# A change to a kernel

A Trainium2 kernel in Tile. Each change is traced through the code before it is run; then its result is given, and at the end why.

## The inputs

From the reference program:

~~~python
D_MODEL = 1024
BATCH = 1
SEQ = 512
DEPTH = 1
DEC_BATCH = 8
DEC_SEQ = 8
PAST_LEN = 2048
PAGE_SIZE = 128
D_CONV = D_MODEL
CONV_WIDTH = 3
HEAD_DIM = 64
N_HEADS = D_MODEL // HEAD_DIM
N_KV_HEADS = 4
GROUP = N_HEADS // N_KV_HEADS
WINDOW = 128
BLOCK = WINDOW
D_FF = 2816
Q_WIDTH = N_HEADS * HEAD_DIM
KV_WIDTH = N_KV_HEADS * HEAD_DIM
IN_WIDTH = 3 * D_CONV + Q_WIDTH + 2 * KV_WIDTH + 2 * D_MODEL
RMS_EPS = 1e-6
NEG_INF = -1e30
kernel_name = 'hybrid_conv_swa_sink_convffn_adaln_step'
_drawn_inputs = setup_inputs
def setup_inputs(seed: int = 0) -> dict:
    key = jax.random.key(seed)
    ks = jax.random.split(key, 24)
    f32 = jnp.float32
    def nrm(k, shape, scale=1.0):
        return jax.random.normal(k, shape, f32) * scale
    buf_len = min(WINDOW, PAST_LEN)
    return {
        'x_prompt': nrm(ks[0], (BATCH, SEQ, D_MODEL)),
        'x_sample': nrm(ks[1], (DEC_BATCH, DEC_SEQ, D_MODEL)),
        'c_prompt': nrm(ks[2], (BATCH, D_MODEL)),
        'c_sample': nrm(ks[3], (DEC_BATCH, D_MODEL)),
        'state_conv': nrm(ks[4], (DEPTH, DEC_BATCH, CONV_WIDTH - 1, D_CONV)),
        'cache_k_win': nrm(ks[5], (DEPTH, DEC_BATCH, buf_len, N_KV_HEADS, HEAD_DIM)),
        'cache_v_win': nrm(ks[6], (DEPTH, DEC_BATCH, buf_len, N_KV_HEADS, HEAD_DIM)),
        'state_ffn_conv': nrm(ks[7], (DEPTH, DEC_BATCH, CONV_WIDTH - 1, D_FF)),
        'norm1_g': 1.0 + nrm(ks[8], (DEPTH, D_MODEL), 0.01),
        'norm2_g': 1.0 + nrm(ks[9], (DEPTH, D_MODEL), 0.01),
        'w_ada': nrm(ks[10], (DEPTH, D_MODEL, 6 * D_MODEL), 0.3 * D_MODEL ** -0.5),
        'b_ada': nrm(ks[11], (DEPTH, 6 * D_MODEL), 0.01),
        'w_in': nrm(ks[12], (DEPTH, D_MODEL, IN_WIDTH), D_MODEL ** -0.5),
        'conv_w': nrm(ks[13], (DEPTH, CONV_WIDTH, D_CONV), CONV_WIDTH ** -0.5),
        'w_conv_out': nrm(ks[14], (DEPTH, D_CONV, D_MODEL), D_CONV ** -0.5),
        'attn_sinks': nrm(ks[15], (DEPTH, N_HEADS)),
        'w_attn_out': nrm(ks[16], (DEPTH, Q_WIDTH, D_MODEL), Q_WIDTH ** -0.5),
        'w_mix_out': nrm(ks[17], (DEPTH, D_MODEL, D_MODEL), D_MODEL ** -0.5),
        'w_up': nrm(ks[18], (DEPTH, D_MODEL, 2 * D_FF), D_MODEL ** -0.5),
        'ffn_conv_w': nrm(ks[19], (DEPTH, CONV_WIDTH, D_FF), CONV_WIDTH ** -0.5),
        'w_down': nrm(ks[20], (DEPTH, D_FF, D_MODEL), D_FF ** -0.5),
        'final_g': 1.0 + nrm(ks[21], (D_MODEL,), 0.01),
    }
def setup_inputs(seed=0):
    import zlib
    import numpy as np
    out = dict(_drawn_inputs(seed))
    spreads = {}
    factors = {'norm1_g': 11.233,
     'norm2_g': 180.612,
     'b_ada': 2.934,
     'attn_sinks': 200.0,
     'final_g': 160.653,
     'state_conv': 8.0,
     'state_ffn_conv': 5.763,
     'w_attn_out': 6.271}
    for name, (base, spread) in spreads.items():
        noise = np.random.default_rng([zlib.crc32(name.encode()), seed]).standard_normal(out[name].shape)
        drawn = base * np.exp(spread * noise) if base else spread * noise
        out[name] = __import__('jax').numpy.asarray(drawn.astype(out[name].dtype))
    for name, factor in factors.items():
        out[name] = (out[name] * factor).astype(out[name].dtype)
    return out
~~~

## The kernel

This version passes the check below. Parts that the changes do not touch are left out, as marked.

~~~python
from contextlib import ExitStack
import numpy as np
import concourse.bass as bass
import concourse.tile as tile
from concourse import mybir
from concourse._compat import with_exitstack
from concourse.masks import make_identity
F32 = mybir.dt.float32
F32R = mybir.dt.float32r
AF = mybir.ActivationFunctionType
ALU = mybir.AluOpType
AX = mybir.AxisListType
P = 128
D = 1024
NK = D // P
SEQ = 512
NB = 8
NT = SEQ + 64
GRP = [(0, 256), (256, 576)]
NKV = 4
HD = 64
FF = 2816
NF = FF // P
FCH = [(0, 8), (8, 16), (16, 22)]
# ... lines 25 to 30 stand in the diff
W_BUFS = 4
S_BUFS = 5
HT = NT // 2
NORM2 = 5, 0, 3, 1, 3
WARM = 2, 5
PAIR_LOW = {2: "sums1", 3: "al", 4: "dl", 5: "sums2", 6: "bl"}
PAIR_HIGH = {2: "ah", 3: "dh", 5: "bh", 6: "ch"}
CND, CNS, CIND, CSL, CEND = 0, 256, 768, 772, 776
# ... lines 39 to 51 left out
        at = CNS + q * 2 * P
# ... lines 53 to 61 left out
def step_kernel(ctx: ExitStack, tc: tile.TileContext, ins: dict, outs: list):
# ... lines 63 to 67 left out
    wp = ctx.enter_context(tc.tile_pool(name="wp", bufs=3))
# ... lines 69 to 76 left out
    def slot(s, dt=F32, shape=None):
        return ap_.tile(shape or [P, NT], dt, tag="a", name=nm(s))
    def mmps():
        return pm.tile([P, 1024], F32, tag="mm", name=nm("mm"))
    def aux():
        return pa.tile([P, 512], F32, tag="aux", name=nm("aux"))
    pinned = []
    class InOrder:
        def __init__(self, engine):
            self.engine = engine
        def __getattr__(self, name):
            def call(*args, **kwargs):
                done = getattr(self.engine, name)(*args, **kwargs)
                return tc.keep_in_program_order(done) if self in pinned else done
# ... lines 91 to 94 left out
    pinned += [pe, act, dve, pool]
# ... lines 96 to 100 left out
    def sv(t):
        return t[:, 512:576]
    def b8(t):
        return t.rearrange("p (b t) -> p b t", b=8)
# ... lines 105 to 109 left out
    def split_slot(src, s):
        hi, lo = slot(s + "h", F32R), slot(s + "l", F32R)
        split(hi, lo, src)
        return hi, lo
    def load_w(src, nk):
        raw = wp.tile([P, nk, P], F32, tag="raw", name=nm("raw"), bufs=W_BUFS)
        sync.dma_start(raw, src)
        return raw
    def split_w(raw):
        nk = raw.shape[1]
        hi = wp.tile([P, nk, P], F32R, tag="whi", name=nm("whi"), bufs=S_BUFS)
        lo = wp.tile([P, nk, P], F32R, tag="wlo", name=nm("wlo"), bufs=S_BUFS)
        split(hi, lo, raw)
        return (lambda k: hi[:, k, :]), (lambda k: lo[:, k, :])
    def w_split(raw):
        hi, lo = (wp.tile([P, NK, P], F32R, tag=t, name=nm(t), bufs=S_BUFS) for t in ("whi", "wlo"))
        act.activation(hi, raw, AF.Copy)
        low = lambda: dve.tensor_tensor(out=lo, in0=raw, in1=hi.bitcast(F32), op=ALU.subtract)
        return ((lambda k: hi[:, k, :]), (lambda k: lo[:, k, :])), low
    def w_split_adding(raw):
        hi, lo = (wp.tile([P, NK, P], F32R, tag=t, name=nm(t), bufs=S_BUFS) for t in ("whi", "wlo"))
        act.activation(hi, raw, AF.Copy)
        def low():
            act.activation(lo, raw, AF.Copy, scale=-1.0)
            pool.dma_start(lo, raw, accum_op=ALU.add)
        return ((lambda k: hi[:, k, :]), (lambda k: lo[:, k, :])), low
    def split_w_slots(raw):
        nk = raw.shape[1]
        parts = []
        for k0 in range(0, nk, 4):
            n = min(4, nk - k0)
            hi, lo = slot("wh", F32R, [P, n, P]), slot("wl", F32R, [P, n, P])
            split(hi, lo, raw[:, k0 : k0 + n, :])
            parts.append((hi, lo))
        return (lambda k: parts[k // 4][0][:, k % 4, :]), (lambda k: parts[k // 4][1][:, k % 4, :])
    def weights(src, nk):
        return split_w(load_w(src, nk))
    filler = []
    def fill(gen, rate):
        filler[:] = [gen, rate, 0.0]
    ticks = [0]
    def tick():
        ticks[0] += 1
        if filler:
            filler[2] += filler[1]
            while filler and filler[2] >= 1.0:
                filler[2] -= 1.0
                if next(filler[0], True):
                    filler.clear()
    def drain():
        while filler:
            if next(filler[0], True):
                filler.clear()
# ... lines 163 to 171 left out
    def product(w, xs, order=None):
        ps = mmps()
        for k in order or range(len(xs)):
            kstep(halves(ps), w, xs, k)
            tick()
        return pf(ps)
    def product_g(w, xs, g, bank=None, between=None):
        a = aux() if bank is None else bank
# ... lines 180 to 185 left out
    class PairOperands:
        def __init__(self, x, kp, made, values=None, beside=False):
            self.x, self.kp = (x[kp], x[kp + 4]), kp
            self.r = values and (values[kp], values[kp + 4])
            self.made, self.beside = made, beside
        def sums(self):
            if not self.r:
                self.r = slot("r0"), slot("r1")
                for r, (hi, lo) in zip(self.r, self.x):
                    dve.tensor_tensor(out=r, in0=hi.bitcast(F32), in1=lo.bitcast(F32), op=ALU.add)
            (r0, r1), t = self.r, slot("tw")
            self.t = t
            a, b = slice(0, HT), slice(HT, NT)
            dve.tensor_tensor(out=t[:, a], in0=r0[:, a], in1=r0[:, b], op=ALU.subtract)
            dve.tensor_tensor(out=t[:, b], in0=r1[:, b], in1=t[:, a], op=ALU.add)
            dve.tensor_tensor(out=r0[:, b], in0=r0[:, b], in1=r1[:, b], op=ALU.subtract)
            dve.tensor_tensor(out=r0[:, a], in0=r1[:, a], in1=t[:, b], op=ALU.subtract)
        def high(self):
            made, (h0, l0), (h1, l1) = self.made, *self.x
            self.th, self.tl = slot("th", F32R), slot("tl", F32R)
            act.activation(self.th, self.t, AF.Copy)
            if self.kp % 2 == 0:
                made["n4"] = slot("nh", F32R), slot("nl", F32R)
            a, b = slice(0, HT), slice(HT, NT)
            at = (a, b)[self.kp % 2]
            nh, nl = made["n4"]
            self.nh, self.nl = nh[:, at], nl[:, at]
            self.n3_parts = [y[:, b] for y in (h0, l0)]
            if self.beside:
                if self.kp % 2 == 0:
                    made["n3"] = slot("nh", F32R), slot("nl", F32R)
                self.n3_parts = [y[:, at] for y in made["n3"]]
                act.activation(self.n3_parts[0], self.r[0][:, b], AF.Copy)
            made.setdefault("op", {}).setdefault("n3", []).append(tuple(self.n3_parts))
            act.activation(self.nh, self.r[0][:, a], AF.Copy)
            for name, hi, lo, c in (
                ("x00", h0, l0, a), ("x10", h1, l1, a), ("x11", h1, l1, b),
                ("n1", self.th, self.tl, a), ("t2", self.th, self.tl, b), ("n4", nh, nl, at),
            ):
                made.setdefault("op", {}).setdefault(name, []).append((hi[:, c], lo[:, c]))
        def low(self):
            parts = [(self.tl, self.t, self.th), (self.nl, self.r[0][:, :HT], self.nh)]
            if self.beside:
                parts.append((self.n3_parts[1], self.r[0][:, HT:], self.n3_parts[0]))
            for lo, src, hi in parts:
                dve.tensor_tensor(out=lo, in0=src, in1=hi.bitcast(F32), op=ALU.subtract)
        def n3(self):
            if not self.beside:
                split(*self.n3_parts, self.r[0][:, HT:])
        def all(self):
            self.sums()
            self.high()
            self.low()
            self.n3()
    def pair_weights(ra, rb):
        c0, c1 = slice(0, 4), slice(4, 8)
        w = {}
        def add(out, x, y):
            dve.tensor_tensor(out=out, in0=x, in1=y, op=ALU.add)
        def tiles():
            return [wp.tile([P, NK, P], F32R, tag=t, name=nm(t), bufs=S_BUFS) for t in ("whi", "wlo")]
        def high(name, src, get):
            w[name] = hi, lo = get()
            act.activation(hi, src, AF.Copy)
        def low(name, src):
            hi, lo = w[name]
            dve.tensor_tensor(out=lo, in0=src, in1=hi.bitcast(F32), op=ALU.subtract)
        def s3_slots():
            return slot("wh", F32R, [P, 4, P]), slot("wl", F32R, [P, 4, P])
        def sums1():
            w["raw"] = slot("s3", shape=[P, 4, P])
            add(w["raw"], ra[:, c0], rb[:, c0])
            add(rb[:, c0], rb[:, c0], rb[:, c1])
        def sums2():
            add(ra[:, c0], ra[:, c0], rb[:, c0])
            add(ra[:, c1], ra[:, c1], ra[:, c0])
        def named(n0, n1, name):
            hi, lo = w[name]
            w[n0] = (lambda k: hi[:, k, :]), (lambda k: lo[:, k, :])
            if n1:
                w[n1] = (lambda k: hi[:, k + 4, :]), (lambda k: lo[:, k + 4, :])
        def one(name, src, get, n0, n1):
            return (lambda: (high(name, src(), get), named(n0, n1, name))), (lambda: low(name, src()))
        ah, al = one("A", lambda: ra, tiles, "a0", "a1")
        dh, dl = one("D", lambda: w["raw"], s3_slots, "s3", None)
        bh, bl = one("B", lambda: rb, tiles, "s1", "b1")
        ch, cl = one("C", lambda: ra, tiles, "s2", "s4")
        return w, dict(sums1=sums1, sums2=sums2, ah=ah, al=al, bh=bh, bl=bl, ch=ch, cl=cl, dh=dh, dl=dl)
# ... lines 274 to 281 stand in the diff
            (hi, lo), xs = w[wn], x[xn_]
            for k in range(4):
                xh, xl = xs[k]
                passes = (hi(k), xh), (hi(k), xl), (lo(k), xh)
                for n, (wt, xx) in enumerate(passes):
                    matmul(
                        bank, wt, xx, start=not more and k + n == 0, stop=k + n == 5,
                        skip_group_check=more,
                    )
                tick()
            if at in (1, 3):
                act.copy(p1 if at == 1 else p5, bank)
            elif at == 2:
                dve.tensor_tensor(out=u, in0=Y, in1=p1, op=ALU.subtract)
            elif at == 4:
                out_a0(X)
            elif at == 6:
                dve.tensor_tensor(out=v, in0=Y, in1=p1, op=ALU.subtract)
                out_b0(v, W, ALU.add)
                out_b1(v, p5, ALU.subtract)
            elif at == 7:
                out_a1(Z, u, ALU.subtract)
            if at in steps:
                steps[at]()
        if 0 in steps:
            steps[0]()
        part(1, X, "a0", "x00")
        part(2, Y, "s2", "t2")
        part(3, Z, "s1", "n1")
        part(4, X, "a1", "x10", True)
        part(5, W, "b1", "n4")
        part(6, Y, "s3", "n3", True)
        part(7, Z, "s4", "x11", True)
    def kpm(w, m0, k0=0, nk=NK):
        return w[k0 * P : (k0 + nk) * P, m0 : m0 + P].rearrange("(k p) m -> p k m", p=P)
    w_in = ins["w_in"][0]
# ... lines 318 to 322 left out
    cs = wp.tile([P, NK, P], F32, tag="raw", name="cs", bufs=W_BUFS).rearrange("p k m -> p (k m)")
    nc.vector.memset(cs[:32], 0.0)
    par = cp.tile([88, P], F32, tag="par", name="par")
    pool.dma_start(par[0:48, :], ins["b_ada"].rearrange("o (r c) -> (o r) c", c=P))
    pool.dma_start(par[48:56, :], ins["norm1_g"].rearrange("o (r c) -> (o r) c", c=P))
    pool.dma_start(par[56:64, :], ins["norm2_g"].rearrange("o (r c) -> (o r) c", c=P))
    pool.dma_start(par[64:88, :], ins["conv_w"].rearrange("o a (r c) -> (o a r) c", c=P))
    xs_tok = []
    def x_load(i):
        hv = []
        for hh in range(2):
            t = slot("x", shape=[P, 512])
            cs = slice(hh * 512, hh * 512 + 512)
            if i < 4:
                load(t, ins["x_prompt"][0, i * P : (i + 1) * P, cs])
            else:
                load(t[:64], ins["x_sample"].flatten_outer_dims()[:, cs])
            hv.append(t)
        xs_tok.append(hv)
    x_load(0)
    load(cs[0:1, :], ins["c_prompt"])
    load(cs[1:9, :], ins["c_sample"])
    aw = []
    def ada1_load(j):
        w = [[], []]
        for y in range(4):
            for x in range(2):
                c = x * D + 2 * j * P
                t = slot("ad", shape=[P, 2, 256])
                rows = ins["w_ada"][0, 2 * y * P : 2 * y * P + 2 * P, c : c + 256]
                done = load(t, rows.rearrange("(k p) m -> p k m", p=P))
                w[x].append(t)
        aw.append(w)
        return done
    def wide_load(c, x):
        raw = wp.tile([P, 4, 256], F32, tag="raw", name=nm("raw"), bufs=W_BUFS)
        rows = w_in[x * 512 : x * 512 + 512, c : c + 256]
        load(raw, rows.rearrange("(k p) m -> p k m", p=P))
        return raw
# ... lines 362 to 366 left out
    early_q = wp.tile([P, NK, P], F32, tag="raw", name=nm("raw"), bufs=W_BUFS)
    load(early_q, kpm(w_in, Q0))
    ada1_load(1)
    early.append(wide_load(K0, 1))
# ... lines 371 to 385 left out
    def rows_rsqrt(out, src, n=P):
        dve.tensor_scalar(
            out=out, in0=src, scalar1=1.0 / D, scalar2=EPS, op0=ALU.mult, op1=ALU.add
# ... lines 389 to 397 left out
    def turn_in(i, hh):
        n = P if i < 4 else 64
        a = aux()
# ... lines 401 to 410 left out
    def turn_c():
        a = aux()
# ... lines 413 to 415 left out
        a = aux()
# ... lines 417 to 426 left out
    def spread_group(r, g, rows=(64, P)):
        a = aux()
# ... lines 429 to 435 left out
    def affine(out, sc_blk, g_col, n):
        dve.scalar_tensor_tensor(
# ... lines 438 to 442 left out
            op1=ALU.mult,
# ... lines 444 to 475 left out
    def h_parts(k):
# ... lines 477 to 482 left out
        done = act.activation(sv(hi), sv(t), AF.Copy).ins
# ... lines 484 to 487 left out
        return done, dve.tensor_tensor(out=lo, in0=t, in1=hi.bitcast(F32), op=ALU.subtract).ins
    R = slot("R")
    def row_factors(g):
        c0, c1 = GRP[g]
        act.copy(R[:, c0:c1], spread_group(rs, g, (0, 64)))
    def first_step(js, k):
        xh, xl = h[k]
        parts = [(j, wk[j][n](k), xh) for j in js for n in (0, 1)]
# ... lines 496 to 539 left out
    low = early_high(1, 0)
# ... lines 541 to 584 left out
        for x, (c0, c1) in zip(kps[j], GRP):
# ... lines 586 to 588 left out
    def state_load(src, n):
        parts = []
# ... lines 591 to 597 left out
    with tc.issue_after(last_load.ins):
        raws = []
        for kk in range(2):
            raws.append(wide_load(4352, kk))
    for raw in raws:
# ... lines 603 to 609 left out
    def vt(i):
        return V[i // 2][:, i % 2, :]
    def tok_cols(t, i):
        at = i * P if i < 4 else NT - P
        return t[:, at : at + P]
    for i in range(5):
        ps = aux()
# ... lines 617 to 627 left out
    for i in (3, 4):
        a = aux()
# ... lines 630 to 637 left out
    HALF = (slice(0, 64), slice(64, 128))
# ... lines 639 to 648 left out
    def queries(t, ps=None):
        scale = HD**-0.5 if ps is None else 1.0
        if ps is None:
            ps = product(weights(kpm(w_in, Q0 + t * P), NK), h)
        low = slot("low", F32R, [P, 512])
# ... lines 654 to 657 left out
        for par in range(2):
            q, mine, other = qq[par], HALF[par], HALF[1 - par]
            nc.vector.scalar_tensor_tensor(
                out=low[mine], in0=pv(ps)[mine], scalar=scale, in1=q[mine].bitcast(F32),
                op0=ALU.mult, op1=ALU.subtract,
            )
            nc.gpsimd.dma_start(q[other].bitcast(F32), low[mine].bitcast(F32))
# ... lines 665 to 667 left out
            nc.vector.tensor_scalar(
                out=dst[mine], in0=sv(ps)[mine].rearrange("p (q b t) -> p q b t", q=2, b=4),
                scalar1=scale, scalar2=None, op0=ALU.mult,
# ... lines 671 to 679 left out
    tc.keep_in_program_order(
        nc.gpsimd.dma_start(snk, ins["attn_sinks"][0, :].partition_broadcast(P))
# ... lines 682 to 686 left out
    nc.sync.dma_start(con[:, 0:256], ins["consts"][:, CND : CND + 256])
    nd = con[:, 0:256]
    con2 = slot("con2", shape=[P, 520])
    nc.sync.dma_start(con2, ins["consts"][:, CNS:CEND])
# ... lines 691 to 694 left out
    nc.vector.tensor_scalar(out=nsnk, in0=snk, scalar1=-1.0, scalar2=None, op0=ALU.mult)
    snks = cp.tile([P, 4], F32, tag="snks", name="snks")
    sel = cp.tile([P, 4, 4], F32, tag="sel", name="sel")
    nc.vector.tensor_tensor(
# ... lines 699 to 701 left out
        op=ALU.mult,
    )
    nc.vector.reduce_sum(out=snks, in_=sel, axis=AX.X)
    nsnks = cp.tile([P, 4], F32, tag="nsnks", name="nsnks")
    nc.vector.tensor_scalar(out=nsnks, in0=snks, scalar1=-1.0, scalar2=None, op0=ALU.mult)
    par2 = cp.tile([74, P], F32, tag="par2", name="par2")
    for dst, src in (
        (par2[:66], ins["ffn_conv_w"].rearrange("o a (r c) -> (o a r) c", c=P)),
        (par2[66:], ins["final_g"].rearrange("(r c) -> r c", c=P)),
# ... lines 711 to 714 left out
    def state_in(parts, nm_, n):
        t = cp.tile([P, n, 16], F32, tag=nm_, name=nm_)
        ps = aux()
        for m in range(n):
            c = m % 4 * P
            transpose(ps[:, m * 16 : m * 16 + 16], parts[m // 4][:16, c : c + P], ident[:16, :16])
        nc.scalar.copy(t.rearrange("p m r -> p (m r)"), ps[:, : n * 16])
        return t
    pinned.append(pe)
    ot = [wp.tile([P, 4, NT], F32, tag="oh", name=nm("o"), bufs=2) for _ in range(2)]
    def softmax(s, n, sinks, nsinks, w):
        nmx = sp.tile([P, n], F32, tag="nmx", name=nm("nmx"))
        for x in range(n // 2):
            nc.vector.tensor_reduce(
                out=nmx[:, 2 * x : 2 * x + 2], in_=s[x][:, :, :w], axis=AX.X, op=ALU.max, negate=True
# ... lines 730 to 742 left out
        for x in range(n):
            nc.vector.tensor_scalar(
                out=s[x // 2][:, x % 2, :w], in0=s[x // 2][:, x % 2, :w],
                scalar1=den[:, x : x + 1], scalar2=None, op0=ALU.mult,
            )
    caches = {}
    def cache_load(q):
        caches[q] = []
        for x in (2 * q, 2 * q + 1):
            for src in ("cache_k_win", "cache_v_win"):
                t = slot("cKV", shape=[P, 2, 256])
                nc.sync.dma_start(
                    t, ins[src][0, 2 * x : 2 * x + 2].rearrange("b w h d -> w b (h d)")
                )
                caches[q].append(t)
    def decode_scores(q, s, cV):
        kTc = []
        for raw, v in (caches[q][:2], caches[q][2:]):
            cV.append(v)
            a = aux()
            for b in range(2):
                for j in range(2):
                    at = (b * 2 + j) * P
                    transpose(a[:, at : at + P], raw[:, b, j * P : j * P + P], ident)
            t = slot("kTc", shape=[P, 2, 2, P])
            nc.scalar.copy(t.rearrange("p b j w -> p (b j w)"), a)
            kTc.append(t)
            yield False
        s += [slot("s", shape=[P, 2, 256]) for _ in range(2)]
        S = [aux() for _ in range(2)]
        for j in range(2):
# ... lines 774 to 783 left out
            for hf in range(2):
                matmul(
                    S[hf][:, at + P : at + 2 * P], lhs[HALF[hf]], tok_cols(kT[j][HALF[hf]], 4),
                    start=True, stop=True,
                )
            for hf in range(2):
                hd = 2 * j + hf
                nc.vector.scalar_tensor_tensor(
# ... lines 792 to 798 stand in the diff
        pt = []
        for kt in range(2):
            a = aux()
            for hd in range(4):
                transpose(
                    a[:, hd * P : hd * P + P], s[hd // 2][:, hd % 2, kt * P : kt * P + P], ident
                )
# ... lines 806 to 824 stand in the diff
                src = src[:, 2 * j + hf]
                dst = ot[j][:, 2 * hf : 2 * hf + 2, c]
                nc.scalar.copy(
                    dst[HALF[hf]].rearrange("p g (b t) -> p g b t", b=4), src[:, hf]
                )
                nc.scalar.copy(
# ... lines 831 to 837 stand in the diff
    def prompt_scores(hd, i, ss):
        w = 256 if i else P
        k0 = (i - 1) * P if i else 0
        ss += [slot("s", shape=[P, 2, 256]) for _ in range(2)]
        kh, kl = (x[:, k0 : k0 + 256] for x in KS[hd])
        for x in range(2):
            S = aux()
            for e in range(2):
# ... lines 846 to 849 left out
            for e in range(2):
                nc.vector.scalar_tensor_tensor(
                    out=ss[x][:, e, :w], in0=nd[:, 256 - w : 256],
                    scalar=2.0 ** (-8.0 * (4 * hd + 2 * x + e + 1) / 16),
                    in1=S[:, e * 256 : e * 256 + w], op0=ALU.mult, op1=ALU.add,
                )
    def prompt_turn(hd, i, ss):
        pts = []
        for kt in range(2 if i else 1):
            a = aux()
# ... lines 860 to 865 left out
            t = slot("pt", shape=[P, 512])
            nc.scalar.copy(t, a)
            pts.append(t)
        return pts
    def prompt_values(hd, i, pts):
        nkt = len(pts)
        O = aux()
        for n in range(2 * nkt):
            kt, par = n // 2, n % 2
            done = nc.tensor.matmul(
                O[HALF[par], :256],
                vt(i - nkt + 1 + kt)[:, hd * 64 : hd * 64 + 64],
# ... lines 878 to 880 left out
            if n:
                tc.keep_in_program_order(done)
        nc.scalar.copy(
            ot[hd // 2][:, 2 * (hd % 2) : 2 * (hd % 2) + 2, i * P : i * P + P],
            O[:, :256].rearrange("p (g c) -> p g c", g=2),
        )
    def attention():
        scored = turned = None
        for n in range(18):
# ... lines 890 to 892 left out
            if arg:
                yield from prompt_ready(*arg)
# ... lines 895 to 900 left out
            yield False
            if arg:
                h4 = slice(4 * arg[0], 4 * arg[0] + 4)
                softmax(scored[2], 4, snk[:, h4], nsnk[:, h4], 256 if arg[1] else P)
            yield False
        filler[1] = 0.5
        waiting = None
        for n in range(3):
            s, more = [], []
            if n < 2:
                yield from decode_scores(n, s, more)
            if waiting is not None:
                yield from waiting
# ... lines 914 to 919 left out
    def b10(t):
        return t[:, 514:594].rearrange("p (b e) -> p b e", b=8)
    def conv(u, w0, w1, w2, st):
        nc.gpsimd.tensor_copy(out=b10(u)[:, :, 0:2], in_=st.rearrange("p (b e) -> p b e", b=8))
# ... lines 924 to 927 left out
    def conv_taps(y, u, w1, w2):
        for at, w in ((1, w1), (2, w2)):
            dve.scalar_tensor_tensor(
                out=y[:, :592], in0=u[:, at : at + 592], scalar=w, in1=y[:, :592],
                op0=ALU.mult, op1=ALU.add,
            )
    def conv_times(ps, y):
        t = slot("cy")
        dve.tensor_tensor(out=pv(t), in0=pv(ps), in1=pv(y), op=ALU.mult)
        dve.tensor_tensor(out=b8(sv(t)), in0=b8(sv(ps)), in1=b10(y)[:, :, 0:8], op=ALU.mult)
        return t
    def keep_state(u, m):
        nc.gpsimd.tensor_copy(out=sto[:, m, 0:2], in_=u[:, 512:514])
        nc.gpsimd.tensor_copy(
            out=sto[:, m, 2:18].rearrange("p (b e) -> p b e", b=8), in_=b10(u)[:, :, 8:10]
        )
    def state_out(n, dst_p, dst_s):
        for m0 in range(0, n, 4):
            c = min(4, n - m0)
            a = aux()
# ... lines 948 to 951 left out
            cs = slice(m0 * P, (m0 + c) * P)
            nc.gpsimd.dma_start(dst_p.rearrange("o b r c -> (o b r) c")[:, cs], t[0:2, : c * P])
            nc.gpsimd.dma_start(dst_s.rearrange("o b r c -> (o b r) c")[:, cs], t[2:18, : c * P])
    def side_by_side(ps, ks, cols):
        order = [(k, j) for k in reversed(ks) for j in (3, 0, 1, 2)]
        for n, (k, j) in enumerate(order):
            done = nc.tensor.matmul(
# ... lines 959 to 961 left out
            if n:
                tc.keep_in_program_order(done)
    def modulation(c0):
        ps = aux()
        cols = {}
        def rows(k):
            cols[k] = [slot("ada", shape=[P, 512]) for _ in range(4)]
            for j, t in enumerate(cols[k]):
                c = c0 + 512 * j
                sync.dma_start(t, ins["w_ada"][0, k * P : k * P + P, c : c + 512])
        rows(0)
        yield False
        rows(1)
        yield False
        for k in range(0, NK, 2):
            yield False
            side_by_side(ps, (k, k + 1), cols)
            for kk in (k + 2, k + 3):
                if kk < NK:
                    rows(kk)
            yield False
        row = slot("row", shape=[P, 512])
        nc.scalar.copy(row, ps)
        t = aux()
        yield False
        for cc in range(4):
            transpose(t[:, cc * P : cc * P + P], row[:, cc * P : cc * P + P], ident)
        b0 = c0 // P
        nc.vector.tensor_tensor(
            out=modT[:, b0 : b0 + 16, :].rearrange("p (j c) r -> p j c r", j=4),
            in0=t.rearrange("p (c j r) -> p j c r", c=4, j=4)[:, :, :, 0:9],
            in1=parT[:, b0 : b0 + 16]
            .rearrange("p (j c) -> p j c", j=4)
            .unsqueeze(3)
            .to_broadcast([P, 4, 4, 9]),
            op=ALU.add,
        )
        yield False
# ... lines 1000 to 1012 stand in the diff
            tc.keep_in_program_order(
                nc.gpsimd.dma_start(
                    dst[:, 0:120, :].rearrange("b (x w) c -> b x (w c)", x=2),
                    src[0].rearrange("b w h d -> b w (h d)")[:, 8:128, :].rearrange(
                        "b (x w) c -> b x (w c)", x=2
                    ),
                )
            )
        if 1 <= m <= 3:
# ... lines 1022 to 1028 stand in the diff
            a = aux()
            transpose(a[:, :74], par2, ident[:74, :74])
# ... lines 1031 to 1037 stand in the diff
            out=b10(u)[:, :, 2:10], in0=b8(sv(ps)), in1=b8(sv(c_sb)), op=ALU.mult
# ... lines 1039 to 1046 stand in the diff
        def a0(ps):
            act.activation(sa[:, :HT], ps, AF.Sigmoid)
        def a1(x, y, op):
            dve.tensor_tensor(out=sa[:, HT:], in0=x, in1=y, op=op)
            act.activation(sa[:, HT:], sa[:, HT:], AF.Sigmoid)
        def b0(x, y, op):
            dve.tensor_tensor(out=sb[:, :HT], in0=x, in1=y, op=op)
        def b1(x, y, op):
            dve.tensor_tensor(out=sb[:, HT:], in0=x, in1=y, op=op)
# ... lines 1056 to 1063 stand in the diff
        if n < len(gate_cols):
            raws[n] = [load_w(kpm(w_in, gate_cols[n] + c), NK) for c in (0, P)]
    def conv_out(m, w):
        ps = product(w, gcv)
# ... lines 1068 to 1090 stand in the diff
    def gated(m):
        if sg[m] is not None:
            dve.tensor_tensor(out=ya[m], in0=ya[m], in1=sg[m], op=ALU.mult)
            sg[m] = None
    for n in range(len(gate_cols)):
        if n + 1 < len(gate_cols):
            gate_raws(n + 2)
            after, steps = pair_weights(*raws[n + 1])
            steps = in_turn(steps)
            if n >= 4:
                steps[5] = lambda m=2 * n - 8: gated(m)
                steps[7] = lambda m=2 * n - 7: gated(m)
        else:
            w_next[0] = weights(kpm(wao, 0), NK)
            raw = load_w(kpm(wao, 4 * P), NK)
            steps = {
# ... lines 1107 to 1113 stand in the diff
    part_o(NK)
    gb = sg[NK:]
    pinned.append(sync)
    filler[1] = 11 / 44
    w_mix = ins["w_mix_out"][0]
    mixed, values, made_mix = [None] * NK, [None] * NK, {}
    ops, steps = [], {}
    order = [m for kp in range(4) for m in (kp, kp + 4)]
    def mixed_in(m, ps, between):
        values[m] = t = gb[m]
        dve.tensor_tensor(out=t, in0=ps, in1=t, op=ALU.mult)
        dve.tensor_tensor(out=t, in0=t, in1=ya[m], op=ALU.add)
# ... lines 1126 to 1130 left out
    def w_high(i):
        src = kpm(wao, order[i] * P) if i < NK else kpm(w_mix, 0)
        w_next[i], lows[i] = w_split(load_w(src, NK))
    lows = {}
    w_high(2)
    for i, m in enumerate(order):
        ps = product(w_next.pop(i), o)
        if i + 2 in lows:
            lows.pop(i + 2)()
        if i == 1:
            raws = [load_w(kpm(w_mix, c * P), NK) for c in (1, 2)]
            w_pair, steps = pair_weights(*raws)
            del raws
        between = [steps[n] for n in PAIR_LOW.get(i, "").split()]
        if i and i % 2 == 0:
            between.append(op.low)
# ... lines 1147 to 1151 left out
        if i % 2:
            op = PairOperands(mixed, i // 2, made_mix, values, beside=True)
            op.sums()
            op.high()
        if i == 4:
            ffn_state = state_load(ins["state_ffn_conv"], NF)
# ... lines 1158 to 1160 left out
    op.low()
    steps["cl"]()
    drain()
    def residual(ps, xt, blk, c0=0, c1=NT):
        p1 = min(c1, 512)
        dve.scalar_tensor_tensor(
            out=xt[:, c0:p1], in0=ps[:, : p1 - c0], scalar=modT[:, blk, 0:1], in1=xt[:, c0:p1],
            op0=ALU.mult, op1=ALU.add,
        )
        if c1 > 512:
            t = sp.tile([P, 64], F32, tag="rt", name=nm("rt"))
            dve.tensor_tensor(
                out=b8(t), in0=b8(ps[:, p1 - c0 :]), in1=bc(modT[:, blk, 1:9]), op=ALU.mult
            )
            dve.tensor_tensor(out=sv(xt), in0=sv(xt), in1=t, op=ALU.add)
    acc = slot("acc")
    def squares(xt, m, c0=0, c1=NT):
        if m == 0:
            act.activation(acc[:, c0:c1], xt[:, c0:c1], AF.Square)
        else:
            sq = slot("sq")
            act.activation(sq[:, c0:c1], xt[:, c0:c1], AF.Square)
            dve.tensor_tensor(
                out=acc[:, c0:c1], in0=acc[:, c0:c1], in1=sq[:, c0:c1], op=ALU.add
# ... lines 1185 to 1188 left out
    w_up, w_dn = ins["w_up"][0], ins["w_down"][0]
    def first_w():
        w, low = w_split_adding(load_w(kpm(w_up, (0, NF, 1)[len(ws)] * P), NK))
        low()
        return w
    raws = [load_w(kpm(w_mix, c * P), NK) for c in (3, 4)]
    def late_weights(m):
        late.append(split_w_slots(load_w(kpm(w_mix, m * P), NK)))
    def mix_pair(w, ma, mb, steps):
        def out(m, c0, c1):
            def done(x, y, op):
                dve.tensor_tensor(out=y, in0=x, in1=y, op=op)
                residual(y, x1[m], 16 + m, c0, c1)
            return done
        def a0(ps):
            residual(ps, x1[ma], 16 + ma, 0, HT)
        pair_product(w, made_mix["op"], steps, a0, out(ma, HT, NT), out(mb, 0, HT), out(mb, HT, NT))
    ps = product(w_next.pop(NK), mixed, order)
# ... lines 1207 to 1209 left out
    w_pair2, steps = pair_weights(*raws)
    steps = in_turn(steps)
    steps[5] = lambda: squares(x1[0], 0)
    steps[6] = lambda: late_weights(5)
    mix_pair(w_pair, 1, 2, steps)
    steps = {
        1: lambda: squares(x1[1], 1), 2: lambda: late_weights(6), 3: lambda: squares(x1[2], 2),
        4: lambda: late_weights(7), 5: lambda: ws.append(first_w()),
    }
    mix_pair(w_pair2, 3, 4, steps)
    def mix_late(m, g, between=None):
        ps = product_g(late[m - NK + 3], mixed, g, between=between)
# ... lines 1222 to 1224 left out
        if (m, g) == (NK - 3, 1):
            ws.append(first_w())
# ... lines 1227 to 1229 left out
    def norm2_rows(g):
        a = aux()
# ... lines 1232 to 1238 left out
    def norm2_scale(g, k):
        c0, c1 = GRP[g]
# ... lines 1241 to 1244 left out
        dve.scalar_tensor_tensor(
            out=t[:, c0:p1], in0=x1[k][:, c0:p1], scalar=A2[:, k, 0:1], in1=R[g][:, : p1 - c0],
            op0=ALU.mult, op1=ALU.mult,
        )
        if c1 > 512:
            s = sv(t)
            nc.gpsimd.tensor_tensor(out=b8(s), in0=b8(sv(x1[k])), in1=bc(A2[:, k, 1:9]), op=ALU.mult)
            dve.tensor_tensor(out=s, in0=s, in1=R[g][:, p1 - c0 :], op=ALU.mult)
            nc.gpsimd.tensor_tensor(
                out=b8(s), in0=b8(s), in1=bc(modT[:, 24 + k, 1:9]), op=ALU.add
            )
        return t
    def norm2_parts(g, k, t):
        c0, c1 = GRP[g]
# ... lines 1259 to 1261 left out
        act.activation(hi[:, c0:p1], t[:, c0:p1], AF.Identity, bias=B)
        dve.scalar_tensor_tensor(
            out=lo[:, c0:p1], in0=t[:, c0:p1], scalar=B, in1=hi[:, c0:p1].bitcast(F32),
            op0=ALU.add, op1=ALU.subtract,
        )
        if c1 > 512:
            split(sv(hi), sv(lo), sv(t))
# ... lines 1269 to 1273 left out
    ws.append(first_w())
# ... lines 1275 to 1321 left out
    class FfnTile:
# ... lines 1323 to 1352 left out
        def high(self):
            self.hi = slot("fh", F32R)
            act.activation(self.hi, self.t, AF.Copy)
        def low(self):
            lo = slot("fl", F32R)
            dve.tensor_tensor(out=lo, in0=self.t, in1=self.hi.bitcast(F32), op=ALU.subtract)
            fa.append((self.hi, lo))
# ... lines 1360 to 1391 left out
    def merged(*parts):
        out = {}
        for at in range(8):
            fs = [f for p in parts for f in p.get(at, [])]
            if fs:
                out[at] = lambda fs=fs: [f() for f in fs]
        return out
# ... lines 1399 to 1413 left out
    for at, (g, k) in enumerate(pend):
# ... lines 1415 to 1437 left out
    tiles = [FfnTile(m) for m in range(4)]
    ops = [PairOperands(h2, kp, made2, h2_raw) for kp in range(4)]
# ... lines 1440 to 1445 left out
    raw = [load_w(kpm(w_up, c), NK) for c in (FF + 2 * P, 3 * P)]
# ... lines 1447 to 1453 left out
    w_v2, low = w_split_adding(raw[0])
# ... lines 1455 to 1466 left out
    w_a3, low = w_split_adding(raw[1])
    low()
    raw = load_w(kpm(w_up, FF + 3 * P), NK)
# ... lines 1470 to 1479 left out
    w_v3, low = w_split_adding(raw)
    low()
    ops[3].sums()
    steps = pair.prepare()
# ... lines 1484 to 1507 left out
    n3 = [op.n3 for op in ops]
    pairs = {4: pair, 5: nxt}
    for m0, m1 in FCH:
        if m0:
            fa = []
        before = None
        for m in range(max(m0, 4), m1):
# ... lines 1515 to 1520 left out
            else:
                wd = {}
                raw = [down_load(j, m0, m1) for j in range(2)]
# ... lines 1524 to 1527 left out
            before = pair
# ... lines 1529 to 1562 left out
        def summed(m, c0=0, c1=NT, last=False):
# ... lines 1564 to 1572 left out
        def final_rows(g, sq=None):
            a = mmps()
            i0, i1, step = (0, 2, 512) if g == 0 else (2, 5, 2)
            parts = [acc3] if sq is None else [acc3, sq]
# ... lines 1577 to 1584 left out
        ps = [mmps() for _ in range(2)]
# ... lines 1586 to 1634 left out
def kernel(**inputs):
# ... lines 1636 to 1643 left out
    for name, a in arrays.items():
        args[name[3:]] = nc.dram_tensor(name, a.shape, mybir.dt.from_np(a.dtype), kind="ExternalInput").ap()
# ... lines 1646 to 1653 left out
~~~

## The check

Each version is built for the chip and then run in the instruction-level simulator with its race detector on. The run must end, and the outputs must be finite and agree with the reference within bounds. A version can fail by a data race, a semaphore race, a deadlock, NaN or inf, wrong values, a read of memory that it has not written, or a refusal by the build. The simulator fills memory that was never written with NaN and refuses most reads of bytes that still belong to an earlier tile. Tile gives a tile its slot at its first write; tiles of one tag take their slots in the order in which the code first writes them, while other ready work may be reordered; a deadlock over slots is found when the kernel is built. The race detector takes semaphore waits and drains, with what follows from them, as order. Queue order serves between TensorE's matmuls and transposes, except in the row-tile case below; on another engine it does not order a compute instruction's write after an earlier compute instruction's read, whatever the distance. It also counts as data races, when nothing orders them, two engines on one PSUM bank and 32-partition quadrant, reads included; two matmuls from different row tiles of one tiling mode into one bank and quadrant; and two Pool instructions in which different Q7 cores both read or both write the same 16 partitions, the cores being counted from each operand's start partition. A wait on an engine's compute instruction covers its earlier compute instructions. Most reads of SBUF or PSUM bytes last written under another tensor's name are refused, padding included.

## Change 1, to the kernel above

~~~diff
--- before.py
+++ after.py
@@ -25,6 +25,7 @@
 LATE = 4
 Q_TICKS = 8
 CACHE_AT = 15, 16
+ATT_RATE, ADDING_FROM, B_PAIRS = 0.215, 3, (4, 6)
 EPS = 1e-6
 NEG = -1e33
 A_BUFS = 57
@@ -274,8 +275,11 @@
     def in_turn(t):
         order = {0: "sums1 ah al", 2: "dh dl sums2", 3: "bh bl", 4: "ch cl"}
         return {at: (lambda names=names: [t[n]() for n in names.split()]) for at, names in order.items()}
-    def pair_product(w, x, steps, out_a0, out_a1, out_b0, out_b1):
-        X, Y, Z, W = (t[:, :HT] for t in (aux(), mmps(), mmps(), aux()))
+    def pair_product(w, x, steps, out_a0, out_a1, out_b0, out_b1, aside=True):
+        if aside:
+            X, Y, Z, W = (t[:, :HT] for t in (aux(), mmps(), mmps(), aux()))
+        else:
+            X, Y, W, Z = (t[:, c : c + HT] for t in (mmps(), mmps()) for c in (0, 512))
         keep, uv = slot("p15"), slot("uv")
         p1, p5, u, v = keep[:, :HT], keep[:, HT:], uv[:, :HT], uv[:, HT:]
         def part(at, bank, wn, xn_, more=False):
@@ -792,7 +796,7 @@
                     out=s[j][:, hf, :], in0=nds[:, q, :], scalar=slo[:, hd : hd + 1],
                     in1=S[hf][:, at : at + 256], op0=ALU.mult, op1=ALU.add,
                 )
-            yield False
+        yield False
         softmax(s, 4, snks, nsnks, 256)
         yield False
     def decode_values(q, s, cV):
@@ -806,19 +810,22 @@
             t = slot("pt", shape=[P, 512])
             nc.scalar.copy(t, a)
             pt.append(t)
-            yield False
+        yield False
         yield False
         c = slice(512 + 32 * q, 512 + 32 * q + 32)
+        O = aux()
+        p4 = pt[0].rearrange("p (h b r) -> p h b r", h=4, b=4)
+        o4 = O.rearrange("p (h b r) -> p h b r", h=4, b=4)
         for j in range(2):
-            O = aux()
-            matmul(O, vt(4)[:, j * P : j * P + P], pt[1], start=True, stop=False)
-            p4 = pt[0].rearrange("p (h b r) -> p h b r", h=4, b=4)
-            o4 = O.rearrange("p (h b r) -> p h b r", h=4, b=4)
+            hs = slice(2 * j, 2 * j + 2)
+            own = slice(j * 256, j * 256 + 256)
+            matmul(O[:, own], vt(4)[:, j * P : j * P + P], pt[1][:, own], start=True, stop=False)
             for b in range(4):
                 matmul(
-                    o4[:, :, b, :], cV[b // 2][:, b % 2, j * P : j * P + P], p4[:, :, b, :],
+                    o4[:, hs, b, :], cV[b // 2][:, b % 2, j * P : j * P + P], p4[:, hs, b, :],
                     start=False, stop=(b == 3),
                 )
+        for j in range(2):
             oX = slot("oX", shape=[P, 2, 32])
             for hf in range(2):
                 src = O[HALF[hf]].rearrange("p (h b x g t) -> p h x g b t", h=4, b=4, x=2, g=2)
@@ -831,7 +838,7 @@
                     oX[HALF[hf]].rearrange("p g (b t) -> p g b t", b=4), src[:, 1 - hf]
                 )
                 nc.sync.dma_start(dst[HALF[1 - hf]], oX[HALF[hf]])
-            yield False
+        yield False
     def prompt_ready(hd, i):
         while 4 * hd + 3 not in QS or ticks[0] < ready[hd]:
             yield False
@@ -1000,13 +1007,23 @@
     def modulations():
         yield from modulation(4096)
         yield True
+    def first_modulation():
+        yield from modulation(2048)
+        yield True
     def beside_conv():
         yield from attention()
-        filler[1] = 13 / 76
-        yield from modulation(2048)
         yield True
-    fill(beside_conv(), 0.19)
-    gcv = []
+    fill(beside_conv(), ATT_RATE)
+    wco, wao = ins["w_conv_out"][0], ins["w_attn_out"][0]
+    gcv, ys, made = [], {}, {}
+    ops = [PairOperands(h, kp, made) for kp in range(4)]
+    def conv_w(c0):
+        raw = load_w(kpm(w_in, c0), NK)
+        if len(gcv) + len(ys) < ADDING_FROM:
+            return split_w(raw)
+        w, low = w_split_adding(raw)
+        low()
+        return w
     for m in range(NK):
         if m in (5, 6):
             src, dst = ((ins["cache_k_win"], nks), (ins["cache_v_win"], nvs))[m - 5]
@@ -1022,7 +1039,11 @@
             key_parts(m)
             for t in (2 * m, 2 * m + 1):
                 queries(t)
-        ps = product(weights(kpm(w_in, 1024 + m * P), NK), h)
+        if m == NK - 1:
+            raws = [load_w(kpm(w_in, (B_PAIRS[0] + j) * P), NK) for j in range(2)]
+            w_pair, steps = pair_weights(*raws)
+            steps = in_turn(steps)
+        ps = product(conv_w(1024 + m * P), h)
         if m == 0:
             stT = state_in(st_conv, "stT", NK)
         if m == 1:
@@ -1031,7 +1052,10 @@
             nc.scalar.copy(par2T, a[:, :74])
         c_sb = slot("c")
         nc.scalar.copy(c_sb, ps)
-        ps = product(weights(kpm(w_in, 2048 + m * P), NK), h)
+        if m >= NK - 4:
+            ops[m - NK + 4].sums()
+            ops[m - NK + 4].high()
+        ps = product(conv_w(2048 + m * P), h)
         u = padded()
         nc.vector.tensor_tensor(out=u[:, 2:514], in0=pv(ps), in1=pv(c_sb), op=ALU.mult)
         nc.vector.tensor_tensor(
@@ -1039,8 +1063,61 @@
         )
         keep_state(u, m)
         y = conv(u, parT[:, 64 + m : 65 + m], parT[:, 72 + m : 73 + m], parT[:, 80 + m : 81 + m], stT[:, m, :])
-        ps = product(weights(kpm(w_in, m * P), NK), h)
-        gcv.append(split_slot(conv_times(ps, y), "g"))
+        if m >= NK - 4:
+            ops[m - NK + 4].low()
+        if m == NK - 1:
+            for n in sorted(steps):
+                steps[n]()
+        if m < B_PAIRS[0]:
+            ps = product(conv_w(m * P), h)
+            gcv.append(split_slot(conv_times(ps, y), "g"))
+        else:
+            ys[m] = y
+    drain()
+    pinned += [act, dve]
+    def merged(*parts):
+        out = {}
+        for at in range(8):
+            fs = [p[at] for p in parts if at in p]
+            if fs:
+                out[at] = lambda fs=fs: [f() for f in fs]
+        return out
+    def b_pair(m, w, steps):
+        ya, yb, n = ys.pop(m), ys.pop(m + 1), 512 - HT
+        ta, tb = slot("cy"), slot("cy")
+        def a0(ps):
+            dve.tensor_tensor(out=ta[:, :HT], in0=ps, in1=ya[:, :HT], op=ALU.mult)
+        def b0(x, y, op):
+            dve.tensor_tensor(out=tb[:, :HT], in0=x, in1=y, op=op)
+            dve.tensor_tensor(out=tb[:, :HT], in0=tb[:, :HT], in1=yb[:, :HT], op=ALU.mult)
+        def later(t, yy):
+            def done(x, y, op):
+                dve.tensor_tensor(out=y, in0=x, in1=y, op=op)
+                dve.tensor_tensor(out=t[:, HT:512], in0=y[:, :n], in1=yy[:, HT:512], op=ALU.mult)
+                nc.gpsimd.tensor_tensor(
+                    out=b8(sv(t)), in0=b8(y[:, n:]), in1=b10(yy)[:, :, 0:8], op=ALU.mult
+                )
+            return done
+        pair_product(w, made["op"], steps, a0, later(ta, ya), b0, later(tb, yb), aside=False)
+        return ta, tb
+    before, w_next = [], {}
+    def g_split():
+        for t in before:
+            gcv.append(split_slot(t, "g"))
+        before.clear()
+    for m in B_PAIRS:
+        parts = [{0: lambda: [op.n3() for op in ops]}] if m == B_PAIRS[0] else [{4: g_split}]
+        if m != B_PAIRS[-1]:
+            raws = [load_w(kpm(w_in, (m + 2 + j) * P), NK) for j in range(2)]
+            after, t = pair_weights(*raws)
+            parts.append(in_turn(t))
+        else:
+            raw = [load_w(kpm(wco, j * P), NK) for j in range(2)]
+            parts.append({n: lambda j=j: w_next.update({j: split_w(raw[j])}) for j, n in ((0, 2), (1, 3))})
+        done = b_pair(m, w_pair, merged(*parts))
+        before += done
+        w_pair = after if m != B_PAIRS[-1] else None
+    g_split()
     state_out(NK, ncv_p[:], ncv_s[:])
     def sigmoid_pair(w, steps):
         sa, sb = slot("sg"), slot("sg")
@@ -1056,8 +1133,7 @@
             act.activation(sb, sb, AF.Sigmoid)
         pair_product(w, made["op"], steps, a0, a1, b0, b1)
         return [sa, sb]
-    ya, made = [], {}
-    wco, wao = ins["w_conv_out"][0], ins["w_attn_out"][0]
+    ya = []
     gate_cols = [c + m * P for c in (4608, 5632) for m in range(0, NK, 2)]
     raws = {}
     def gate_raws(n):
@@ -1068,23 +1144,18 @@
         t = slot("ya")
         act.copy(t, ps)
         ya.append(t)
-    for m in range(NK - 1):
-        w = weights(kpm(wco, m * P), NK)
-        if m >= 3:
-            PairOperands(h, m - 3, made).all()
-        conv_out(m, w)
-    w_last = weights(kpm(wco, (NK - 1) * P), NK)
     gate_raws(0)
-    pinned += [pe, act, dve]
     w, steps = pair_weights(*raws[0])
     steps = in_turn(steps)
-    for n in sorted(steps):
-        steps[n]()
-    gate_raws(1)
-    conv_out(NK - 1, w_last)
-    drain()
+    for m in range(NK):
+        conv_out(m, w_next.pop(m))
+        if m + 2 < NK:
+            w_next[m + 2] = weights(kpm(wco, (m + 2) * P), NK)
+        if m >= 3 and steps:
+            steps.pop(min(steps))()
+            if not steps:
+                gate_raws(1)
     sg, o = [], []
-    w_next = {}
     def part_o(n):
         for k in range(len(o), n):
             o.append(split_slot(ot[k // 4][:, k % 4, :], "o"))
@@ -1107,7 +1178,10 @@
                 0: lambda: gated(6), 1: lambda: gated(7), 3: lambda: part_o(2), 4: lambda: part_o(3),
                 5: lambda: w_next.update({1: split_w(raw)}), 6: lambda: part_o(5), 7: lambda: part_o(7),
             }
+        if n == 0:
+            fill(first_modulation(), 13 / 120)
         if n + 1 == len(gate_cols):
+            drain()
             fill(modulations(), 2 / 28)
         sg += sigmoid_pair(w, steps)
         w = after
~~~

### Trace

**Step 1, the hunks in order.**
- Constants: `ATT_RATE, ADDING_FROM, B_PAIRS = 0.215, 3, (4, 6)`.
- `pair_product`: with `aside=False`, X, Y, W, Z come from two `mmps()` tiles.
- `decode_scores`: one `yield` leaves the j loop.
- `decode_values`: one `aux()` bank O for both j, columns `own`.
- Fillers: `modulation(2048)` moves into `first_modulation`; `ops`, `ys`, `made` and `conv_w` appear.
- Conv loop: operands are made at m = 4..7, a weight pair at m = 7, and b-products happen only for m < 4.
- `b_pair`, `merged`, `g_split`: tags "a", "raw", "whi", "wlo", "mm".
- `conv_out` loop: rolling `w_next`, gate steps popped from m = 3.
- Gate loop: `fill(first_modulation(), 13 / 120)` at n = 0, and `drain()` before `modulations()`.

**Step 2, banks with `aside=False`.** The generator yields tile A at 0 and 512, then tile B at 0 and 512. So X = A[0:288], Y = A[512:800], W = B[0:288], Z = B[512:800]. A bank holds 512 fp32, so the four lie in four banks. X starts in part 1 and is continued in part 4 by `more=True`; Y takes parts 2 and 6, Z parts 3 and 7, W part 5. No `start=True` falls in a bank whose sum is still to be continued. The names come out as X, Y, W, Z, matching the unpacking.

**Step 3, shared bank in `decode_values`.** Does the start for j = 1 damage j = 0? For j = 0, the start writes columns 0:256 and four matmuls add on `o4[:, 0:2, b, :]`, the same 256 columns in four strided parts. Then j = 1 starts on 256:512. The Trainium skill's PSUM page says `first_mm` clears bits for the whole bank but not data. Group 0 has had its last addition, so its sums remain. The danger would be reordering; `pinned.append(pe)` stands before attention. The `matmul` helper's definition is left out. The readers take `src[:, 2 * j + hf]`, heads 2j and 2j+1, exactly `hs`. Rows `HALF[hf]` hold that KV head's values. The copies follow both groups in the code, and a scalar read and a PE write in one bank are ordered by Tile.

**Step 4, when h is overwritten.** `n3` with `beside=False` splits into `h0[:, HT:]`, destroying half of h[0..3]. Does any full product of h come later? The last is `conv_w(2048 + m * P)` at m = 7, since b-products stop at m = 3 and `queries` runs only for m up to 3. `n3` runs at step 0 of the m = 4 pair, after `drain()`. It reads `r[0][:, HT:]`, left by `sums` and not touched by `low`. Part 6 reads "n3" afterwards. The matmul reads before it are tracked on the same tiles. The placement is sound.

**Step 5, `b_pair` arithmetic and legality.** Part 4 gives `ta[:, :288] = X * ya`. Part 6 calls `b0(v, W, add)`: tb = v + W, then times `yb[:, :288]`. Next, `done(v, p5, subtract)` writes p5 = v - p5; n = 224, so `t[:, 288:512] = y[:, :224] * yy[:, 288:512]`. The Pool operand is `y[:, 224:288]`, 64 columns as 8 by 8, against `b10(yy)[:, :, 0:8]`. That agrees with `conv_times`. Part 7 writes u = Z - u. The Pool inputs p5 and u sit in `keep` and `uv`, SBUF slots, so the ban on PSUM is kept. Each DVE operation has at most one PSUM input. Columns 0:288, 288:512 and 512:576 together cover `ta` and `tb` before `split_slot` reads them.

**Step 6, order of `gcv`.** It holds 0..3 after the loop. At m = 6, step 4, `before` is [4, 5] and is split, then cleared. After the pair it is [6, 7], split by the last `g_split()`. `product(w, gcv)` sees eight in order. The first `merged` takes single callables; the later redefinition takes lists and has its own callers below it.

**Step 7, weight slots.** "whi" has 5. At m = 7 the two products and A, B, C make five. In the m = 4 pair a new A takes a slot left by a finished product, and B takes the other. C comes at step 4, after part 4 has read the old A for the last time. At m = 6, A, B, C plus the splits at steps 2 and 3 make five. In `conv_out`, m = 3 runs `sums1 ah al`, m = 4 the D step, m = 5 B, m = 6 C and then `gate_raws(1)`; at m = 7 `steps` is empty. "raw" has 4: at m = 7 a pair plus two products; later the gate pair plus at most two streaming loads. No cycle arises.

**Step 8, "a" slots in the gate loop.** Pair operands take h 16, th/tl 8 and n4 4, so 28. At n = 2: ya 8, sg 6, keep and uv 2, D slots up to 5, modulation columns 8. The total is 57 against `A_BUFS = 57`. The rate gives about 3 steps per pair, so the last `side_by_side` falls near tick 9 of n = 3, before that pair writes `sa` in part 4. Even a shortage waits first on releases by PE work already issued. modT blocks 16 to 31 are already complete at the `drain()` at n = 7, before `residual` and the norm2 steps read them.

**Step 9, "a" slots in the conv loop.** At m = 7: h 16, gcv 8, ys 4, r0 4, th/tl 8, n4 4, so 44, plus D and temporaries. Would decode caches still be live? Eighteen rounds of at least two steps at 0.215 take about 167 ticks. The loop gives at least 24 + 120 + 64 = 208. The remaining 41 at rate 0.5 give some 20 steps, against about 14 for decode, with waits in `prompt_ready` unknown. Decode should be over near the end. The slots of `kT`, `V`, `QS` and of `padded()` are in left-out lines, so this total cannot be formed.

**Step 10, adding split.** From the fourth weight on, lo = -hi is written by ACT, then the Pool DMA accumulates raw. The skill's DMA page allows accumulate on SWDGE only, and this is issued by `pool`. Accumulation must wait for the ACT write; both touch `lo`, a tracked tile. Its readers are traced later.

**Step 11, weighing.** No printed line leads to a fault. The riskiest new access is the overwrite of `h0[:, HT:]` by `n3`, closed by its place at step 0 of the first pair, after the last product over h. What remains is slot pressure around the four kept `ys` tiles, which hidden lines decide. The forecast is a pass.

Verdict before the run: it passes the check (chance of passing: 77 in 100).

### Result

The version passed the check.

## Why change 1 passed

A near version deadlocked:

~~~text
DeadlockException: Deadlock detected!
Tile raw651_4325 (needed by I-4326, InstDMACopy from kernel.py::90) is waiting for a slot of tag 'raw' of pool 'wp' (bufs=4); all of that tag's slots are held by raw622_4031, raw623_4033, raw644_4263, raw645_4265.
If the tiles on a line above must be live at the same time, raise bufs= for their tag or give some of them another tag.
  line 1724, in kernel: with _tile.TileContext(nc, **_TC) as tc:
~~~

From that version to this one:

~~~diff
--- before.py
+++ after.py
@@ -1152,8 +1152,8 @@
         if m + 2 < NK:
             w_next[m + 2] = weights(kpm(wco, (m + 2) * P), NK)
-        if m == 3:
-            gate_raws(1)
         if m >= 3 and steps:
             steps.pop(min(steps))()
+            if not steps:
+                gate_raws(1)
     sg, o = [], []
     def part_o(n):
~~~

The place that the near version's message names is tag `raw`, with `W_BUFS = 4`. `gate_raws(0)` holds two slots until the in-place sums and the splits `bh bl` and `ch cl` are done. `steps` has keys 0, 2, 3 and 4, popped at m = 3, 4, 5 and 6. The loop also streams w_conv_out tiles through `raw`, the last at m = 5 (`m + 2` = 7). `if not steps: gate_raws(1)` fires only at m = 6, after `cl`. Until then two slots are left for streaming, and no streaming load follows.

The near version called `gate_raws(1)` at `m == 3`. The message lists four holders, likely the two pairs: raw622_4031 and raw623_4033, then raw644_4263 and raw645_4265. The waiting raw651_4325 is likely the m = 4 load of weight 6. First pair: its last readers stand at m = 5 and 6, on `act` and `dve`, both in `pinned`, behind the split of the waiting tile. Second pair: it is read only in the gate loop. So no slot comes free.

That same-tag tiles take slots in code order is the check's rule; pinning comes from the code, and the holders from the message. The near deadlock was found while building, so nothing reached a chip.

The trace in hindsight. Step 7 decided it: "m = 6 C and then `gate_raws(1)`" and "the gate pair plus at most two streaming loads" are right, though it did not ask what an earlier call would do. Step 10 is false in its count. "From the fourth weight on": `len(gcv) + len(ys)` counts finished m, so nine weights use `split_w` and the tenth, at m = 3, is the first adding one. "Its readers are traced later" is true of the code, though no later step follows them. Step 8's "Even a shortage waits first on releases" was a guess; its sum of 57 recounts. Step 9 left its total open because of left-out lines, and step 3 noted that the `matmul` helper's definition is not printed. The pass settles at the build that `a` does not deadlock over slots, and in the simulator that the shared bank O gives accepted values.

To carry over. When a prefetch of a pair shares a small tag with streaming loads, count the tag's holders at each trip, and check that the pair already held has had its last pinned reader before the next pair is first written, or that enough slots remain for every streaming load in between.
